# A change to a kernel

A Trainium2 kernel in raw Bass. Each change is traced through the code before it is run; then its result is given, and at the end why.

## The inputs

From the reference program:

~~~python
D_MODEL = 1024
BATCH = 1
SEQ = 1024
DEPTH = 2
GRID_W = 64
CTX_LEN = 256
HEAD_DIM = 64
EPS = 1e-6
A_HEADS = 8
A_KV_HEADS = 2
A_GROUP = A_HEADS // A_KV_HEADS
A_Q = A_HEADS * HEAD_DIM
A_KV = A_KV_HEADS * HEAD_DIM
A_IN = A_Q + 2 * A_KV
Q_BLOCK = 128
ROPE_THETA = 10000.0
ROPE_FREQS = HEAD_DIM // 4
B_GROUPS = 8
B_CH = 64
B_WIDTH = B_GROUPS * B_CH
CHUNK = 128
C_HEADS = 8
C_W = C_HEADS * HEAD_DIM
NA_MAX_ROWS = 8
NA_COLS = 16
D_CH = 512
CONV_W = 31
MIX_WIDTH = A_Q + B_WIDTH
EVEN_IN = A_IN + 2 * B_WIDTH
ODD_IN = 3 * C_W + 2 * D_CH
N_EVEN = (DEPTH + 1) // 2
N_ODD = DEPTH // 2
N_EXPERTS = 16
N_GROUPS = 4
EXPERTS_PER_GROUP = N_EXPERTS // N_GROUPS
TOPK_GROUPS = 1
TOP_K = 2
D_EXPERT = 512
MOE_BLOCK = 256
kernel_name = 'hybrid_flow_backbone'
~~~

The reference program's inputs, by name, type and shape:

~~~text
x: float32 [1, 1024, 1024]
c: float32 [1, 1024]
ctx: float32 [1, 256, 1024]
c_ctx: float32 [1024]
router_w: float32 [1024, 16]
router_b: float32 [16]
ada_w: float32 [2, 1024, 6144]
ada_b: float32 [2, 6144]
norm1_g: float32 [2, 1024]
norm2_g: float32 [2, 1024]
ev_w_in: float32 [1, 1024, 1792]
ev_w_out: float32 [1, 1024, 1024]
a_q_norm: float32 [1, 64]
a_k_norm: float32 [1, 64]
b_v_norm: float32 [1, 512]
b_ws: float32 [1, 8, 128, 128]
b_bs: float32 [1, 8, 128]
od_w_in: float32 [1, 1024, 2560]
od_w_out: float32 [1, 1024, 1024]
c_q_norm: float32 [1, 64]
c_k_norm: float32 [1, 64]
c_rpb: float32 [1, 8, 15, 31]
d_dw: float32 [1, 31, 512]
d_dw_b: float32 [1, 512]
d_ln_g: float32 [1, 512]
d_ln_b: float32 [1, 512]
moe_w_gate: float32 [2, 16, 1024, 512]
moe_w_up: float32 [2, 16, 1024, 512]
moe_w_down: float32 [2, 16, 512, 1024]
~~~

## The kernel

This version passes the check below. Parts that the changes do not touch are left out, as marked.

~~~python
from contextlib import ExitStack
import numpy as np
import concourse.bass as bass
from concourse import mybir
F32 = mybir.dt.float32
F32R = mybir.dt.float32r
I32 = mybir.dt.int32
ALU = mybir.AluOpType
ACT = mybir.ActivationFunctionType
AX = mybir.AxisListType
P = 128
D = 1024
KD = D // P
SEQ, CTX = 1024, 256
LT, CT = SEQ // P, CTX // P
NT = LT + CT
HD = 64
GRID_W = 64
# ... lines 19 to 21 left out
BW = 512
# ... lines 23 to 36 left out
def bc(ap, dim, n):
    v = ap.unsqueeze(dim)
    shape = list(v.shape)
    shape[dim] = n
# ... lines 41 to 48 left out
class Phase:
    def __init__(self, nc, name):
        self.nc, self.name, self.ctx, self.sems = nc, name, ExitStack(), []
    def __enter__(self):
        self.ctx.__enter__()
        return self
    def __exit__(self, *a):
        if self.sems:
            self.nc.clear_and_free_semaphores(self.sems)
            self.nc.all_engine_barrier()
        return self.ctx.__exit__(*a)
    def sb(self, name, shape, dt=F32):
        return self.ctx.enter_context(self.nc.sbuf_tensor(f"{self.name}_{name}", shape, dt))
    def alias(self, name, other, shape, dt=F32):
        at = self.nc.lookup_mloc(other).addr
        return self.nc.alloc_sbuf_tensor_at(f"{self.name}_{name}", shape, dt, offset=at)
    def ps(self, name, shape, dt=F32):
        return self.ctx.enter_context(self.nc.psum_tensor(f"{self.name}_{name}", shape, dt))
    def sem(self, name):
        self.sems.append(self.nc.alloc_semaphore(f"{self.name}_{name}"))
        return self.sems[-1]
def as_f32(ap):
    return ap.bitcast(F32)
class ModulationPart:
    COLS = 2 * D
    def __init__(self, ph, k, l, ada_w, ada_b, ring, sets=(0, 1, 2)):
        nc = ph.nc
        self.sets, self.units = sets, len(sets) * KD
        self.nc, self.k, self.l, self.ada_w, self.ada_b, self.RING = nc, k, l, ada_w, ada_b, ring
        self.w = [ph.sb(f"mod_w{i}", [P, self.COLS]) for i in range(ring)]
        self.bias = ph.sb("mod_bias", [P, len(sets), 512])
        self.row = ph.sb("mod_row", [P, len(sets), 512])
        self.acc = [ph.ps(f"mod_acc{s}", [P, 512]) for s in sets]
        self.b_in = ph.sem("mod_b_in")
        self.w_in = [ph.sem(f"mod_w_in{i}") for i in range(ring)]
        self.w_used, self.row_ready, self.stored = ph.sem("mod_w_used"), ph.sem("mod_row_ready"), ph.sem("mod_stored")
# ... lines 85 to 91 left out
    def load(self, eng, a=0, b=None):
# ... lines 93 to 120 left out
def modulation(nc, k, c, c_ctx, ada_w, ada_b, weights):
    with Phase(nc, "mod") as ph:
        part = ModulationPart(ph, k, 0, ada_w, ada_b, 4)
# ... lines 124 to 160 left out
class NormStage:
    def __init__(self, ph, k, l, tiles, src_of, two_streams):
        nc = ph.nc
        self.nc, self.k, self.l, self.tiles, self.src_of = nc, k, l, tiles, src_of
        self.n = len(tiles)
        self.nv = 2 if two_streams else 1
        self.x = [ph.sb(f"x{p}", [P, D]) for p in range(2)]
        self.junk = ph.sb("junk", [P, D], mybir.dt.bfloat16)
        self.ss = ph.sb("ss", [P, 2])
        self.ms = ph.sb("ms", [P, 2])
        self.rstd = ph.sb("rstd", [P, 2])
        self.hf = ph.sb("hf", [P, KD, P])
        self.hi = [ph.sb(f"hi{p}", [P, KD, P], F32R) for p in range(2)]
        self.lo = [ph.sb(f"lo{p}", [P, KD, P], F32R) for p in range(2)]
        self.cols = ph.sb("cols", [P, 3, self.nv, KD])
        self.gain = ph.sb("gain", [P, KD])
        self.col_rows = ph.sb("col_rows", [(2 * self.nv + 1) * KD, P])
        self.pt = [ph.ps(f"pt{h}", [P, 4, P]) for h in range(2)]
        s = ph.sem
        self.x_in = [s("x_in0"), s("x_in1")]
        self.cols_in, self.cols_turned, self.cols_copied, self.cols_ready = s("cols_in"), s("cols_turned"), s("cols_copied"), s("cols_ready")
        self.sq_done, self.ms_done, self.rstd_done, self.xn_done = s("sq_done"), s("ms_done"), s("rstd_done"), s("xn_done")
        self.pt_full, self.hf_ready, self.hi_done, self.lo_done = s("pt_full"), s("hf_ready"), s("hi_done"), s("lo_done")
        self.tile_used = None
    def load_columns(self, sp):
        k, l = self.k, self.l
        for v in range(self.nv):
            for j, what in enumerate((SH1, SC1)):
                at = (2 * v + j) * KD
# ... lines 190 to 255 left out
    def round_hi(self, act, i):
# ... lines 257 to 259 left out
        self.nc.scalar.activation(self.hi[i % 2][:, :, :], self.hf[:, :, :], ACT.Copy).then_inc(self.hi_done, 1)
# ... lines 261 to 264 left out
    def product(self, out, i, w_hi, w_lo, cols):
        a, b = cols
        hi, lo = self.hi[i % 2], self.lo[i % 2]
# ... lines 268 to 272 left out
    def first_products(self, pe, w, outs):
        hi, lo = self.hi[0], self.lo[0]
# ... lines 275 to 282 left out
class CombinedNorm(NormStage):
    def __init__(self, ph, k, l, tiles, src_of):
        NormStage.__init__(self, ph, k, l, tiles, src_of, True)
        self.gate = ph.sb("gate", [P, D])
        self.y = [[ph.sb(f"y{j}{p}", [P, D]) for p in range(2)] for j in range(2)]
        s = ph.sem
        self.gate_in, self.summed, self.gated = s("gate_in"), s("summed"), s("gated")
        self.weighed, self.mixed = s("weighed"), s("mixed")
        self.y_in = [[s(f"y_in{j}{p}") for p in range(2)] for j in range(2)]
        self.stored = [s(f"stored{p}") for p in range(2)]
    def load_gate(self, sp, v):
        if v:
            sp.wait_ge(self.gated, LT)
        sp.dma_start(self.gate[:, :], self.k.mod_d[0, v, G2 * D:(G2 + 1) * D].partition_broadcast(P)).then_inc(self.gate_in, 16)
    def gather(self, pool, i):
        p = i % 2
        if i >= 2:
            pool.wait_ge(self.xn_done, i - 1)
            pool.wait_ge(self.stored[p], 16 * (i // 2))
# ... lines 302 to 318 left out
    def store(self, sp, i):
        sp.wait_ge(self.summed, i + 1)
        sp.dma_start(self.k.x_d[i * P:(i + 1) * P, :], self.y[1][i % 2][:, :]).then_inc(self.stored[i % 2], 16)
# ... lines 322 to 326 left out
            act.wait_ge(self.ms_done, i - 1)
        self.nc.scalar.activation(self.junk[:, :], self.y[1][i % 2][:, :], ACT.Square,
                                  accum_out=self.ss[:, i % 2:i % 2 + 1]).then_inc(self.sq_done, 1)
    def scale(self, dve, i):
        dve.wait_ge(self.rstd_done, i + 1)
# ... lines 332 to 343 stand in the diff
        self.hi_done, self.lo_done = ph.sem(f"{name}_hi_done"), ph.sem(f"{name}_lo_done")
    def load(self, sp, a=0, b=None):
        for i, (c, h) in list(enumerate(self.pieces))[a:b]:
            if i >= self.RAW:
                sp.wait_ge(self.lo_done, i - self.RAW + 1)
            sp.dma_start(self.raw[i % self.RAW][:, :], self.src_of(c)[:, h * self.half:(h + 1) * self.half]
                         ).then_inc(self.raw_in[i % self.RAW], 16)
    def round_hi(self, act, a=0, b=None):
        for i, (c, h) in list(enumerate(self.pieces))[a:b]:
            act.wait_ge(self.raw_in[i % self.RAW], 16 * (i // self.RAW + 1))
            self.nc.scalar.activation(self.hi[:, c, h * self.half:(h + 1) * self.half], self.raw[i % self.RAW][:, :],
                                      ACT.Copy).then_inc(self.hi_done, 1)
    def rest_lo(self, dve, a=0, b=None):
        for i, (c, h) in list(enumerate(self.pieces))[a:b]:
            s = slice(h * self.half, (h + 1) * self.half)
            dve.wait_ge(self.hi_done, i + 1)
            self.nc.vector.tensor_tensor(self.lo[:, c, s], self.raw[i % self.RAW][:, :], as_f32(self.hi[:, c, s]),
                                         ALU.subtract).then_inc(self.lo_done, 1)
    def wait_all(self, pe):
        pe.wait_ge(self.lo_done, len(self.pieces))
def even_weights(ph, w_in):
    return SplitWeights(ph, "w", KD, A_IN + 2 * BW, lambda i: w_in[i * P:(i + 1) * P, :], ring=2)
def project_even(nc, k, w, q_norm, k_norm, v_norm, ws, bs, rope):
    with Phase(nc, "pe") as ph:
# ... lines 368 to 397 left out
        S = {x: ph.sem(x) for x in (
            "small_in bs_in rope_ready ws_ready gemm_q gemm_kv gemm_u gemm_v sq_q stat_q rqk_done qn_done v_copied "
            "r1_done r2_done q_ready k_ready q_out0 q_out1 kT_full kT_hi kT_done u_done vz_done sqv_done statv_done rv_done "
            "vn_done mix_full m_ready m_out0 m_out1 chain_v chain_p").split()}
# ... lines 402 to 404 left out
        with nc.Block() as block:
# ... lines 406 to 416 left out
            def _(act):
                act.dma_start(tk[:, :, :, :], rope).then_inc(S["small_in"], 16)
                for g, src in ((gq, q_norm), (gk, k_norm)):
                    act.dma_start(g[:, 0, :], src.partition_broadcast(P)).then_inc(S["small_in"], 16)
# ... lines 421 to 501 left out
            def _(dve):
# ... lines 503 to 506 left out
                for g in range(2):
                    dve.wait_ge(S["ws_ready"], g + 1)
                    src = (ps_q, ps_u)[g]
# ... lines 510 to 513 left out
                for i in range(NT + 1):
# ... lines 515 to 556 left out
                    if i:
# ... lines 558 to 567 left out
                        nc.vector.tensor_tensor(k.k0_both[HD:P, :, bass.ts(j, P)],
                                                ps_kT[HD:P, 0:2 * P].rearrange("p (g t) -> p g t", g=2),
                                                as_f32(kT_hi[HD:P, :, :]), ALU.subtract).then_inc(S["kT_done"], 1)
# ... lines 571 to 577 left out
            def _(pe):
# ... lines 579 to 602 left out
                for j in range(NT):
# ... lines 604 to 606 left out
                    if j == 0:
                        ns.transposes(pe, 1)
                        ns.first_products(pe, w, ((ps_q[:, :], (0, 512), S["gemm_q"]), (ps_kv[:, 0:256], (512, 768), S["gemm_kv"]),
                                                  (ps_u[:, :], (768, 1280), S["gemm_u"]), (ps_v[:, :], (1280, 1792), S["gemm_v"])))
                        continue
                    ns.product(ps_q[:, :], j, w.hi, w.lo, (0, 512)).then_inc(S["gemm_q"], 1)
# ... lines 613 to 616 left out
                    ns.product(ps_kv[:, 0:256], j, w.hi, w.lo, (512, 768)).then_inc(S["gemm_kv"], 1)
# ... lines 618 to 620 left out
                    ns.product(ps_u[:, :], j, w.hi, w.lo, (768, 1280)).then_inc(S["gemm_u"], 1)
                    if j:
                        pe.wait_ge(S["vz_done"], j)
                    ns.product(ps_v[:, :], j, w.hi, w.lo, (1280, 1792)).then_inc(S["gemm_v"], 1)
                finish(NT - 1)
def conv_weights(ph, w_in, o):
# ... lines 627 to 638 stand in the diff
def project_tiles(nc, k, w, o, dw, dw_b, ln_g, ln_b):
    CC = o.CC
    with Phase(nc, "pc") as ph:
        tiles = list(range(NT))
# ... lines 643 to 647 left out
        S = {x: ph.sem('conv_' + x) for x in (
            "taps_in taps_full taps_ready cols_in zero_ready gemm_a gemm_g sg_done y_ready yT_full yT_done").split()}
        h_out = [ph.sem(f"h_out{p}") for p in range(2)]
        ns.tile_used = S["gemm_g"]
        with nc.Block() as block:
            @block.sync
            def _(sp):
# ... lines 655 to 658 left out
                o.w_qk.load(sp, 0, 2)
                ns.store(sp, 0)
                for i in range(NT):
# ... lines 662 to 666 left out
                    for n, src in enumerate((ns.hi, ns.lo)):
                        sp.dma_start(k.hT_d[i, n], as_f32(src[i % 2][:, :, :])).then_inc(h_out[i % 2], 16)
                    if i + 1 < LT:
                        o.w_qk.load(sp, 2 * i + 2, 2 * i + 4)
# ... lines 671 to 674 left out
                    if 2 <= i < 5:
                        sp.dma_start(o.cols[:, i - 2, :], (dw_b, ln_g, ln_b)[i - 2].rearrange("(c p) -> p c", p=P),
                                     allow_slow_non_contiguous=True).then_inc(S["cols_in"], 16)
                for p in range(2):
                    sp.wait_ge(ns.stored[p], 16 * NT // 2)
# ... lines 680 to 763 left out
            def _(pe):
# ... lines 765 to 782 left out
                for j in range(1, LT):
# ... lines 784 to 786 left out
                    ns.product(ps_g[:, :], j, w.hi, w.lo, (BW, 2 * BW)).then_inc(S["gemm_a"], 1)
                    transpose_y(j - 1)
                    ns.product(ps_a[:, :], j, w.hi, w.lo, (0, BW)).then_inc(S["gemm_g"], 1)
                transpose_y(LT - 1)
                ns.transposes(pe, NT - 1)
def project_heads(nc, k, w, o, q_norm, k_norm):
    H = BW // HD
    QT, CC = o.QT, o.CC
    NQ = SEQ // QT
    DIAG = {2: 6, 3: 5, 4: 5, 5: 5, 6: 5, 7: 5}
    with Phase(nc, "po") as ph:
        w_v = o.w_in[:, 2 * BW:3 * BW]
        wv_hi, wv_lo = w.hi[:, :, 0:BW], w.lo[:, :, 0:BW]
        wv_raw = [ph.sb(f"wv_raw{i}", [P, BW]) for i in range(2)]
        h_hi, h_lo = ([w.hi[:, :, BW + 2 * P * s + P * n:BW + 2 * P * s + P * (n + 1)] for s in range(2)] for n in range(2))
        acc = ph.alias("acc", w.lo, [P, KD, 2 * BW])[:, :, BW:2 * BW]
# ... lines 803 to 811 left out
        mean_w, eps = ph.sb("mean_w", [P, P]), ph.sb("eps", [P, 1])
        ps_q, ps_k, ps_v, ps_kT, ps_qT = (ph.ps(f"ps_{x}", [P, BW]) for x in ("q", "k", "v", "kT", "qT"))
        ps_c, ps_mu, ps_var = (ph.ps(f"ps_{x}", [P, QT]) for x in ("c", "mu", "var"))
        mu_bank, var_bank = (ps_mu, ps_c), (ps_var, ps_q)
        S = {x: ph.sem('head_' + x) for x in (
# ... lines 817 to 822 stand in the diff
            return 16 * (5 * min(j, LT) + 3 * max(j - LT, 0))
        def first(j):
            return 0 if j < LT else BW
        def per_head(ap):
            return ap.rearrange("p (h d) -> p h d", d=HD)
        def part(q):
            return acc.rearrange("p (c q) t -> p q c t", q=NQ)[:, q]
        with nc.Block() as block:
            @block.sync
            def _(sp):
                def load(j):
                    if j >= 2:
                        sp.wait_ge(S["gemm_v"], j - 1)
                    for n, dst in enumerate((h_hi, h_lo)):
                        sp.dma_start(as_f32(dst[j % 2]), k.hT_d[j, n]).then_inc(h_in[j % 2], 16)
                def store(j):
                    t = slice(j * P, (j + 1) * P)
                    sp.wait_ge(S["kT_done"], j + 1)
                    sp.wait_ge(S["v_copied"], j + 1)
                    parts = [(k.kh_d, k_hi), (k.kl_d, k_lo)]
                    if j < LT:
                        sp.wait_ge(S["qT_done"], j + 1)
                        parts += [(k.qh_d, q_hi), (k.ql_d, q_lo)]
                    for dst, src in parts:
                        sp.dma_start(dst[:, t].rearrange("(c p) t -> p c t", p=P), as_f32(src[:, :, :])).then_inc(S["head_out"], 16)
                    sp.dma_start(k.v_d[t, :], v[:, :]).then_inc(S["head_out"], 16)
                load(0)
                for n, src in enumerate((q_norm, k_norm)):
                    sp.dma_start(gains[:, n, :], src.partition_broadcast(P)).then_inc(S["gains_in"], 16)
# ... lines 852 to 854 left out
                    sp.dma_start(wv_raw[c % 2][:, :], w_v[c * P:(c + 1) * P, :]).then_inc(wv_in[c % 2], 16)
                    if c == 1:
                        load(1)
                for j in range(NT):
# ... lines 859 to 869 stand in the diff
                    act.wait_ge(S["prod_full"], 1)
                    nc.scalar.activation(acc[:, q, :], ps_c[:, :], ACT.Identity, bias=o.cols[:, 0, 0:1]).then_inc(S["prod_done"], 1)
                def square(q):
                    act.wait_ge(S["centred"], q + 1)
                    if q:
                        act.wait_ge(S["var_full"], q)
                    nc.scalar.activation(csq[:, :, :], part(q), ACT.Square).then_inc(S["squared"], 1)
# ... lines 877 to 879 left out
                def silu(q):
                    act.wait_ge(S["normed"], q + 1)
                    for c in range(CC):
                        nc.scalar.activation(acc[:, 2 * c + q, :], acc[:, 2 * c + q, :], ACT.Silu, bias=o.cols[:, 2, c:c + 1],
                                             scale=o.cols[:, 1, c:c + 1]).then_inc(S["silu_done"], 1)
# ... lines 885 to 888 left out
                for j in range(NT):
# ... lines 890 to 893 left out
                    if j < LT:
                        act.wait_ge(S["gemm_q"], j + 1)
                        nc.scalar.activation(sq[:, 0:BW], ps_q[:, :], ACT.Square).then_inc(S["sq_done"], 1)
                    act.wait_ge(S["gemm_k"], j + 1)
# ... lines 898 to 904 left out
                    if j:
                        act.wait_ge(S["head_out"], stored(j))
# ... lines 907 to 918 left out
            def _(pool):
                nc.gpsimd.memset(mean_w[:, :], 1.0 / BW).then_inc(S["consts"], 1)
                nc.gpsimd.memset(eps[:, :], EPS).then_inc(S["consts"], 1)
                for c in range(KD):
                    pool.wait_ge(S["wv_hi"], c + 1)
                    nc.gpsimd.tensor_tensor(wv_lo[:, c, :], wv_raw[c % 2][:, :], as_f32(wv_hi[:, c, :]), ALU.subtract).then_inc(S["wv_lo"], 1)
# ... lines 925 to 937 left out
            def _(dve):
                steps = [(t, c) for t in range(CONV) for c in range(CC)]
                done = [0]
                def convolve(n):
                    for t, c in steps[done[0]:done[0] + n]:
                        n = NQ if c else 1
                        dst, src = acc[:, 2 * c:2 * c + n, :], o.yT[:, c, t:t + n * QT].rearrange("p (q t) -> p q t", q=n)
# ... lines 945 to 1003 left out
            def _(pe):
# ... lines 1005 to 1015 left out
                def product(out, j, w_hi, w_lo, a, by_chunk=False):
                    hi, lo = h_hi[j % 2], h_lo[j % 2]
# ... lines 1018 to 1070 left out
class EvenPlan:
    def __init__(self):
        self.tiles = [0, 1, 2, LT, 3, 4, 5, LT + 1, 6, 7]
        self.steps, self.first, self.last = [], {}, {}
        for i, tile in enumerate(self.tiles):
            for g in range(2):
                self.first[i, g] = len(self.steps)
                self.steps += [(i, g, kt) for kt in self.key_tiles(i)]
                self.last[i, g] = len(self.steps) - 1
        self.events, self.banks, self.drains = [], {}, {}
        self.next_bank, self.uses = 0, [0, 0, 0]
        nt = len(self.tiles)
        for what in self.prepare(0):
            self.event(*what)
        for u in range(2):
            self.event('scores', u)
        for i in range(nt):
            a, b = self.first[i, 0], self.last[i, 1] + 1
            side = self.side_work(i)
            for u in range(a, b):
                for what in [x for at, x in side if self.step_of(at, x, b - a) == u - a]:
                    self.event(*what)
                if u + 2 < len(self.steps):
                    self.event('scores', u + 2)
                self.event('values', u)
                if u in (self.last[i, 0], self.last[i, 1]):
                    self.event('drain', i, self.steps[u][1])
        for _, what in self.finish(nt - 1):
            self.event(*what)
# ... lines 1100 to 1136 left out
class BiasRows:
    PART = 4
    NP = GRID_W // PART
    def __init__(self, rpbs, skews):
        self.rpbs, self.skews = rpbs, skews
    def place(self, ph, k):
        self.nc, self.k = ph.nc, k
        self.bias = [ph.sb(f"bias_rows{i}", [8 * 15, P]) for i in range(2)]
        self.skew = [ph.sb(f"skew{i}", [8 * 15, self.PART, P]) for i in range(2)]
        self.rows = [ph.sb(f"rows{i}", [8 * 15, self.PART, P]) for i in range(2)]
        self.zeroed, self.bias_in, self.made = ph.sem("rows_zeroed"), ph.sem("rows_bias_in"), ph.sem("rows_made")
        self.copied = ph.sem("rows_copied")
        self.skew_in = [ph.sem(f"rows_skew_in{p}") for p in range(2)]
        self.out = [ph.sem(f"rows_out{p}") for p in range(2)]
    def load_skew(self, pool, n):
        i, part = divmod(n, self.NP)
# ... lines 1153 to 1163 left out
    def mask(self, pool, n):
        i, part = divmod(n, self.NP)
# ... lines 1166 to 1177 left out
    def tables(self, o):
        out, k = [], self.k
        for h in range(8):
            for half in range(2):
                s = slice(half * GRID_W, (half + 1) * GRID_W)
                for dst, r0, n in ((k.inner_d[o, h, s, :], (3, 4)[o], 8), (k.edge_d[o, h, s, 0, :], (5, 1)[o] - half, 10),
                                   (k.edge_d[o, h, s, 1, :], (1, 5)[o] - half, 10)):
                    src = bass.AP(k.rows_d.tensor, ((o * 8 + h) * 15 + r0) * GRID_W * P + P // 2 - 1,
                                  [[P - 1, GRID_W], [GRID_W * P, n], [1, GRID_W]])
                    out.append((dst.rearrange("p (s c) -> p s c", s=n), src))
        return out
    def copy(self, eng, n):
# ... lines 1190 to 1193 left out
        dst, src = self.tables(o)[m]
# ... lines 1195 to 1197 left out
def attend_even(nc, k, w_out, bias_rows):
# ... lines 1199 to 1201 left out
    with Phase(nc, "at0") as ph:
# ... lines 1203 to 1229 left out
        S = {n: ph.sem(n) for n in (
            "q_in m_in x_in rows_in rows_ready rw_in rw_hi_done rw_ready ones_ready copied scored exp_done valued drained q_hi q_lo max_done "
            "nmx_zero nmx_done shifted summed aT_ready a_hi a_lo m_hi g_full tmp_ready x_added x_stored sq_done ms_done rstd_done "
            "n_scaled h_ready h_stored h_hi router_full router_copied router_turned router_done zero_ready zeroed").split()}
# ... lines 1234 to 1248 left out
        with nc.Block() as block:
            @block.sync
            def _(sp):
# ... lines 1252 to 1266 left out
                for n, (c, half) in enumerate(w.pieces):
                    if n >= w.RAW:
                        sp.wait_ge(w.lo_done, n - w.RAW + 1)
                    dst, src = w.raw[n % w.RAW], w_rows(c)
# ... lines 1271 to 1396 left out
            def _(dve):
                def split_w(a, b):
                    for n in range(a, b):
                        c, half = w.pieces[n]
                        cols = slice(half * 512, (half + 1) * 512)
# ... lines 1402 to 1406 left out
                for ev in plan.events:
# ... lines 1408 to 1424 left out
                    elif what == 'max':
                        n, pieces = ev[2], plan.max_pieces(i)
                        heads, c, _, size = pieces[n]
# ... lines 1428 to 1430 left out
                        src = ps[:, :, :].rearrange("p c t -> p (c t)")[:, 0:len(heads) * size]
# ... lines 1432 to 1490 left out
            def _(pe):
# ... lines 1492 to 1502 left out
                for ev in plan.events:
# ... lines 1504 to 1511 left out
                    elif what == 'max':
                        heads, _, a, size = plan.max_pieces(i)[ev[2]]
# ... lines 1514 to 1557 left out
                    elif what == 'out':
# ... lines 1559 to 1567 left out
                        cols = slice(half * 512, (half + 1) * 512)
                        split_product(ps_g[:, :], aT_hi, aT_lo, w.hi, w.lo, cols).then_inc(S["g_full"], 1)
# ... lines 1570 to 1576 left out
                    elif what == 'router':
# ... lines 1578 to 1582 left out
                        split_product(ps_g[0:NE, 0:P], rw_hi, rw_lo, hT_hi, hT_lo, slice(0, P)).then_inc(S["router_full"], 1)
# ... lines 1584 to 1586 left out
class OddPlan:
    def __init__(self):
        self.units = [(h, g) for h in range(8) for g in range(2)]
        self.steps, self.first, self.last = [], {}, {}
        for u, (h, g) in enumerate(self.units):
            self.first[u] = len(self.steps)
            local = self.local(g)
            self.steps += [(u, LT, 0, 4)] + local[:3] + [(u, LT + 1, 0, 4)] + local[3:]
            self.steps[self.first[u]:] = [(u, *s[1:]) for s in self.steps[self.first[u]:]]
            self.last[u] = len(self.steps) - 1
        self.events, self.banks = [], {}
        self.next_bank, self.uses = 0, [0, 0]
        self.added, n = {}, 0
        for s, (u, kt, c0, c1) in enumerate(self.steps):
            if kt < LT:
                n += 1
            self.added[s] = n
        for j in range(4):
            self.event('max', 0, j)
        self.event('shift', 0)
        for s in range(2):
            self.event('scores', s)
        nu = len(self.units)
        for u in range(nu):
            for s in range(self.first[u], self.last[u] + 1):
                at = s - self.first[u]
                for j in [j for j, turn in enumerate((0, 0, 1, 2)) if u + 1 < nu and turn == at]:
                    self.event('max', u + 1, j)
                if u and self.units[u - 1][0] % 2:
                    if 2 <= at < 6:
                        self.event('invert', u - 1, at - 2)
                    if at == 6:
                        self.event('normal', u - 1)
                if u + 1 < nu and at == 4:
                    self.event('shift', u + 1)
                if s % 4 == 3 and s // 4 < 16:
                    self.event('weights', s // 4)
                if s + 2 < len(self.steps):
                    self.event('scores', s + 2)
                self.event('values', s)
            self.event('drain', u)
        for c in range(4):
            self.event('invert', nu - 1, c)
        self.event('normal', nu - 1)
# ... lines 1631 to 1633 left out
    def table(self, g, kt, c0):
        t0 = 2 * (4 * g + c0 - kt)
        if kt in ((2, 3), (4, 5))[g]:
            return 'edge', t0 + (6, 2)[g]
        return 'inner', t0 + 4
    def event(self, what, *a):
        if what in ('max', 'shift'):
            b = self.next_bank
            self.banks[(what, *a)] = (b, self.uses[b])
# ... lines 1643 to 1659 stand in the diff
        mx = [ph.sb(f"mx{g}", [P, 4, 2]) for g in range(2)]
        nmx = ph.sb("nmx", [P, 4 + P])
        sums, total = ph.sb("sums", [P, 2, 512]), ph.sb("total", [P, 2, 512])
        a = ph.sb("a", [P, 512])
# ... lines 1664 to 1666 left out
        S = {n: ph.sem(n) for n in ("filled filled_pool nmx_done shifted scored added exp_done valued drained inverted a_ready a_hi a_lo").split()}
        bias_in, qk_in, rest_in = ([ph.sem(f"{n}{p}") for p in range(2)] for n in ("bias_in", "qk_in", "rest_in"))
# ... lines 1669 to 1671 left out
            b, n = plan.banks[(what, *x)]
            eng.wait_ge(t_full[b], n + 1)
            return ps_t[b], t_read[b]
        def emptied(eng, what, *x):
# ... lines 1676 to 1711 stand in the diff
                    act.dma_start(vo[h][:, :, h, :], k.v_d.rearrange("(t p) (h d) -> h p t d", p=P, d=HD)[h]).then_inc(rest_in[h], 16)
                for ev in plan.events:
                    what, i = ev[0], ev[1]
                    if what == 'scores':
# ... lines 1716 to 1719 left out
                        if kt < LT:
                            act.wait_ge(S["added"], plan.added[s])
                            src = sb[(plan.added[s] - 1) % 2]
                        else:
                            act.wait_ge(S["scored"], s + 1)
                            src = ps_s[s % 2]
                        nc.scalar.activation(pT[s % 3][:, 0:n], src[:, 0:n], ACT.Exp).then_inc(S["exp_done"], 1)
                    elif what == 'shift':
                        h, g = units[i]
                        ps, read = full(act, *ev)
                        nc.scalar.activation(qr[h % 2][HD:HD + 1, g * 512:(g + 1) * 512], ps[0:1, 0:512], ACT.Copy).then_inc(read, 1)
                    elif what == 'weights':
                        w.round_hi(act, i, i + 1)
                    elif what == 'drain':
# ... lines 1734 to 1737 left out
                        own, other = slice((h % 2) * HD, (h % 2 + 1) * HD), slice((1 - h % 2) * HD, (2 - h % 2) * HD)
                        nc.scalar.activation(sums[own, g, :], ps_o[g][other, :], ACT.Copy)
                        nc.scalar.activation(total[own, g, :], ps_o[g][own, :], ACT.Copy).then_inc(S["drained"], 1)
                        if g == 1 and h + 2 < 8:
                            act.dma_start(vo[h % 2][:, :, h % 2, :], k.v_d.rearrange("(t p) (h d) -> h p t d", p=P, d=HD)[h + 2]
                                          ).then_inc(rest_in[h % 2], 16)
                    elif what == 'normal':
                        h, g = units[i]
                        act.wait_ge(S["a_ready"], h // 2 * 2 + g + 1)
                        nc.scalar.activation(k.a_hi[:, h // 2, g * 512:(g + 1) * 512], a[:, :], ACT.Copy).then_inc(S["a_hi"], 1)
            @block.gpsimd
            def _(pool):
                def load_w(n):
                    c, half = w.pieces[n]
                    pool.dma_start(w.raw[n % w.RAW][:, :], w.src_of(c)[:, half * w.half:(half + 1) * w.half]).then_inc(w.raw_in[n % w.RAW], 16)
# ... lines 1753 to 1756 left out
                for ev in plan.events:
                    what, i = ev[0], ev[1]
                    if what == 'weights':
                        c, half = w.pieces[i]
                        cols = slice(half * w.half, (half + 1) * w.half)
# ... lines 1762 to 1767 left out
                    elif what == 'normal':
# ... lines 1769 to 1771 left out
                        if n > 1:
                            pool.wait_ge(S["a_lo"], n - 1)
                            pool.wait_ge(S["a_hi"], n - 1)
                        nc.gpsimd.tensor_tensor(a[:, :], total[:, g, :], sums[:, g, :], ALU.mult).then_inc(S["a_ready"], 1)
                        pool.wait_ge(S["a_hi"], n)
                        c = slice(g * 512, (g + 1) * 512)
                        nc.gpsimd.tensor_tensor(k.a_lo[:, h // 2, c], a[:, :], as_f32(k.a_hi[:, h // 2, c]), ALU.subtract).then_inc(S["a_lo"], 1)
            @block.vector
            def _(dve):
                for p in range(2):
                    nc.vector.memset(as_f32(k1[p][HD:HD + 1, :]), 1.0).then_inc(S["filled"], 1)
                    nc.vector.memset(inner[p][:, 10 * GRID_W:], 0.0).then_inc(S["filled"], 1)
                    for half, (first, last) in enumerate(((8, 10), (0, 1))):
                        s = slice(half * GRID_W, (half + 1) * GRID_W)
                        nc.vector.memset(inner[p][s, first * GRID_W:last * GRID_W], -BIG).then_inc(S["filled"], 1)
                    nc.vector.memset(inner[p][GRID_W:P, 9 * GRID_W:10 * GRID_W], -BIG).then_inc(S["filled"], 1)
                    for half, (first, last) in enumerate(((9, 10), (0, 2))):
                        s = slice(half * GRID_W, (half + 1) * GRID_W)
                        nc.vector.memset(innerT[p][s, first * GRID_W:last * GRID_W], -BIG).then_inc(S["filled"], 1)
# ... lines 1791 to 1899 left out
def output_odd(nc, k, w):
    tiles = range(LT)
    with Phase(nc, "ou1") as ph:
# ... lines 1903 to 1916 left out
        S = {n: ph.sem(n) for n in (
            "rows_in rows_ready rw_in rw_hi_done rw_ready m_hi m_lo g_full tmp_ready x_added sq_done ms_done rstd_done n_scaled h_ready "
            "h_full h_hi h_lo router_full router_copied router_turned router_done").split()}
        m_in, x_in, x_out, h_out = ([ph.sem(f"{n}{p}") for p in range(2)] for n in ("m_in", "x_in", "x_out", "h_out"))
        with nc.Block() as block:
# ... lines 1922 to 2036 left out
            def _(pe):
# ... lines 2038 to 2060 left out
                for i in tiles:
                    p, t = i % 2, slice(i * P, (i + 1) * P)
                    for half in range(2):
                        cols = slice(half * 512, (half + 1) * 512)
                        if i >= 2:
                            pe.wait_ge(S["tmp_ready"], 2 * (i - 2) + half + 1)
                        for c in range(KD):
                            if c == 4:
                                pe.wait_ge(S["m_lo"], i + 1)
                            hi, lo = (k.a_hi[:, c, t], k.a_lo[:, c, t]) if c < 4 else (m_hi[p][:, c - 4, :], m_lo[p][:, c - 4, :])
# ... lines 2071 to 2084 left out
def moe(nc, k, keep, l, t, nt):
# ... lines 2086 to 2088 left out
    with Phase(nc, f"mw{l}") as ph:
        raw = RawWeights(ph, t['moe_w_gate'][l], t['moe_w_up'][l], t['moe_w_down'][l])
        route(nc, k, l, nt, raw, t['k_lower'], t['k_count'], t['k_token'], t['ada_w'], t['ada_b'])
        experts(nc, k, l, raw, nt)
class RawWeights:
    def __init__(self, ph, w_gate, w_up, w_down):
        self.gate, self.up, self.down = w_gate, w_up, w_down
        self.gu = [ph.sb(f"gu{p}", [P, KD, 2 * F]) for p in range(2)]
        self.d = ph.sb("d", [P, KF, D])
        self.gu_in, self.d_in = [ph.sem(f"gu_in{p}") for p in range(2)], ph.sem("d_in")
# ... lines 2099 to 2105 left out
def route(nc, k, l, nt, raw, lower, count, token, ada_w, ada_b):
    with Phase(nc, f"ro{l}") as ph:
        aff, sel = ph.sb("aff", [P, nt, NE]), ph.sb("sel", [P, nt, NE])
        bias = ph.sb("bias", [P, NE])
        low = ph.sb("low", [P, P])
# ... lines 2111 to 2121 left out
        before = ph.sb("before", [P, nt, NE])
# ... lines 2123 to 2129 left out
        consts_in, bias_in, aff_done, chain_v = ph.sem("consts_in"), ph.sem("bias_in"), ph.sem("aff_done"), ph.sem("chain_v")
# ... lines 2131 to 2133 left out
        part = ModulationPart(ph, k, 1, ada_w, ada_b, 12) if l == 0 else None
# ... lines 2135 to 2248 left out
def experts(nc, k, l, raw, nt):
    most = max_blocks(nt)
    with Phase(nc, f"ex{l}") as ph:
# ... lines 2252 to 2255 left out
        at, nil = (ph.sb(x, [P, 1], I32) for x in ("at", "nil"))
# ... lines 2257 to 2265 left out
        S = {n: ph.sem(n) for n in "slots_in slots_float slots_full slots_ready at_ready x_in g_full gu_full silu_done h_ready h_full h_hi h_lo x_hi gu_hi_done gu_ready d_hi_done d_ready y_out".split()}
# ... lines 2267 to 2286 left out
        def per_block(eng, e, turn):
            count, first = block_range(eng, e)
# ... lines 2289 to 2560 left out
def constants():
# ... lines 2562 to 2573 left out
    for query, key in ((col, col + x - (P // 2 - 1)), (col + x - (P // 2 - 1), col)):
        first = np.clip(query - 8, 0, GRID_W - 16)
# ... lines 2576 to 2581 left out
def build(nc, t, out, stop=None):
    k = Kit()
    k.norm1_g, k.norm2_g, k.router_w, k.router_b = t['norm1_g'], t['norm2_g'], t['router_w'], t['router_b']
    def dram(name, shape, dt=F32):
# ... lines 2586 to 2595 left out
    k.kh_d, k.kl_d = dram("kh_d", [BW, NT * P]), dram("kl_d", [BW, NT * P])
    k.qh_d, k.ql_d = dram("qh_d", [BW, SEQ]), dram("ql_d", [BW, SEQ])
    k.v_d = dram("v_d", [NT * P, BW])
    k.hT_d = dram("hT_d", [NT, 2, P, KD, P])
    k.rows_d = dram("rows_d", [2, 8, 15, GRID_W, P])
    k.edge_d, k.inner_d = dram("edge_d", [2, 8, P, 2, 10 * GRID_W]), dram("inner_d", [2, 8, P, 8 * GRID_W])
# ... lines 2602 to 2607 left out
    with ExitStack() as ctx:
# ... lines 2609 to 2621 left out
        with ExitStack() as keep:
            k.k0_both = keep.enter_context(nc.sbuf_tensor("k0_both", [P, 2, NT * P], F32R))
            k.v0 = keep.enter_context(nc.sbuf_tensor("v0", [P, NT, A_KV], F32))
            with Phase(nc, "pw") as ph:
# ... lines 2626 to 2633 left out
            attend_even(nc, k, t['ev_w_out'][0], BiasRows((t['c_rpb'][0], t['k_rpb_back'][0]), t['k_skew']))
        if stop == 'at0':
            return k
        with ExitStack() as keep:
# ... lines 2638 to 2658 stand in the diff
    return k
def kernel(**inputs):
    import concourse.bacc as bacc
    from concourse.bass_utils import run_bass_kernel_spmd
    nc = bacc.Bacc("TRN2", target_bir_lowering=False, num_devices=1)
    arrays, t = {}, {}
    back = {'k_rpb_back': np.ascontiguousarray(np.asarray(inputs['c_rpb'])[:, :, ::-1, ::-1])}
    for name, a in [(n, np.ascontiguousarray(inputs[n])) for n in _INS] + list(constants().items()) + list(back.items()):
        arrays[f"in_{name}"] = a
        t[name] = nc.dram_tensor(f"in_{name}", a.shape, mybir.dt.from_np(a.dtype), kind="ExternalInput").ap()
    out = nc.dram_tensor("out_0", (1, SEQ, D), F32, kind="ExternalOutput").ap()
# ... lines 2670 to 2672 left out
~~~

## The check

Each version is built for the chip and then run in the instruction-level simulator with its race detector on. The run must end, and the outputs must be finite and agree with the reference within bounds. A version can fail by a data race, a semaphore race, a deadlock, NaN or inf, wrong values, a read of memory that it has not written, or a refusal by the build. The simulator fills memory that was never written with NaN and refuses most reads of bytes that still belong to an earlier tile.

## Change 1, to the kernel above

~~~diff
--- before.py
+++ after.py
@@ -332,12 +332,12 @@
         self.nc.vector.tensor_scalar(self.x[i % 2][:, :], self.y[1][i % 2][:, :], self.rstd[:, i % 2:i % 2 + 1], None,
                                      ALU.mult).then_inc(self.xn_done, 1)
 class SplitWeights:
-    def __init__(self, ph, name, chunks, cols, src_of, raw=None, ring=2):
+    def __init__(self, ph, name, chunks, cols, src_of, raw=None, ring=2, hi=None):
         self.RAW = ring
         self.nc, self.cols, self.src_of = ph.nc, cols, src_of
         self.half = cols // 2
         self.pieces = [(c, h) for c in range(chunks) for h in range(2)]
-        self.hi = ph.sb(f"{name}_hi", [P, chunks, cols], F32R)
+        self.hi = ph.sb(f"{name}_hi", [P, chunks, cols], F32R) if hi is None else hi
         self.lo = ph.sb(f"{name}_lo", [P, chunks, cols], F32R)
         self.raw = raw or [ph.sb(f"{name}_raw{i}", [P, self.half]) for i in range(self.RAW)]
         self.raw_in = [ph.sem(f"{name}_raw_in{i}") for i in range(self.RAW)]
@@ -627,12 +627,58 @@
     raw = ph.alias("raw", o.w_qk.lo, [P, 8, BW])
     return SplitWeights(ph, "w", KD, 2 * BW, lambda i: w_in[i * P:(i + 1) * P, 3 * BW:5 * BW],
                         raw=[raw[:, i, :] for i in range(8)], ring=8)
+class HeadBuffers:
+    SHAPES = (("kb", [P, NT * P], F32R), ("qb", [P, SEQ], F32R), ("edge", [P, 2, 10 * GRID_W], F32),
+              ("inner", [P, 10 * GRID_W + CT * P], F32), ("qr", [P, SEQ], F32R), ("k1", [P, NT * P], F32R),
+              ("edgeT", [P, 2, 10 * GRID_W], F32), ("innerT", [P, 10 * GRID_W], F32))
+    LOADS = 12
+    def __init__(self, place):
+        for name, shape, dt in self.SHAPES:
+            t = place(name, shape, dt)
+            if name == "kb":
+                self.kb = t
+            elif name == "qb":
+                self.qb = t
+            elif name == "edge":
+                self.edge = t
+            elif name == "inner":
+                self.inner = t
+            elif name == "qr":
+                self.qr = t
+            elif name == "k1":
+                self.k1 = t
+            elif name == "edgeT":
+                self.edgeT = t
+            else:
+                self.innerT = t
+    def load_qk(self, sp, k, h, sem):
+        r = slice(h * HD, (h + 1) * HD)
+        for dst, src in ((self.qb[0:HD, :], k.qh_d), (self.qb[HD:P, :], k.qh_d), (self.kb[0:HD, :], k.kh_d), (self.kb[HD:P, :], k.kl_d)):
+            sp.dma_start(as_f32(dst), src[r, :]).then_inc(sem, 16)
+    def load_rest(self, sp, k, h, sem):
+        r = slice(h * HD, (h + 1) * HD)
+        sp.dma_start(as_f32(self.qr[0:HD, :]), k.ql_d[r, :]).then_inc(sem, 16)
+        sp.dma_start(as_f32(self.k1[0:HD, :]), k.kh_d[r, :]).then_inc(sem, 16)
+    def load_tables(self, sp, k, h, o, sem):
+        inner, edge = ((self.inner, self.edge), (self.innerT, self.edgeT))[o]
+        for half in range(2):
+            s, a = slice(half * GRID_W, (half + 1) * GRID_W), (o + half) * GRID_W
+            sp.dma_start(inner[s, a:a + 8 * GRID_W], k.inner_d[o, h, s, :]).then_inc(sem, 16)
+        sp.dma_start(edge[:, :, :], k.edge_d[o, h]).then_inc(sem, 16)
+def overlay(nc, name, at):
+    where = [at]
+    def place(part, shape, dt):
+        t = nc.alloc_sbuf_tensor_at(f"{name}_{part}", shape, dt, offset=where[0])
+        where[0] += 4 * int(np.prod(shape[1:]))
+        return t
+    return place
 class OddShared:
     QT = 4 * P
     CC = BW // P
-    def __init__(self, ph, w_in):
+    def __init__(self, ph, w_in, low):
         self.w_in = w_in
-        self.w_qk = SplitWeights(ph, "w_qk", KD, 2 * BW, lambda i: w_in[i * P:(i + 1) * P, 0:2 * BW])
+        self.w_qk = SplitWeights(ph, "w_qk", KD, 2 * BW, lambda i: w_in[i * P:(i + 1) * P, 0:2 * BW],
+                                 hi=ph.alias("w_qk_hi", low, [P, KD, 2 * BW], F32R))
         self.yT = ph.sb("yT", [P, self.CC, SEQ + 2 * HALO])
         self.taps = ph.sb("taps", [P, self.CC, CONV])
         self.cols = ph.sb("cols", [P, 3, self.CC])
@@ -817,6 +863,8 @@
             "gains_in gemm_q gemm_k gemm_v sq_done sums_done stat_done r_done qk_done q_ready k_ready v_copied kT_full kT_hi kT_done "
             "qT_full qT_hi qT_done head_out wv_hi wv_lo consts diag_ready conv_done prod_full prod_done mu_full centred squared "
             "var_full var_ready root_done normed silu_done stored").split()}
+        head = k.first_head
+        head_in = ph.sem("head_in")
         h_in = [ph.sem(f"h_in{p}") for p in range(2)]
         wv_in = [ph.sem(f"wv_in{p}") for p in range(2)]
         def stored(j):
@@ -859,11 +907,18 @@
                     if j + 2 < NT:
                         load(j + 2)
                     store(j)
+                sp.wait_ge(S["gemm_q"], LT)
+                sp.wait_ge(S["gemm_k"], NT)
+                sp.wait_ge(S["head_out"], stored(NT))
+                head.load_qk(sp, k, 0, head_in)
+                head.load_tables(sp, k, 0, 0, head_in)
+                head.load_rest(sp, k, 0, head_in)
+                head.load_tables(sp, k, 0, 1, head_in)
                 for q in range(NQ):
                     sp.wait_ge(S["silu_done"], CC * (q + 1))
                     sp.dma_start(k.mT_d.rearrange("(c p) t -> p c t", p=P)[:, :, q * QT:(q + 1) * QT], part(q)).then_inc(S["stored"], 16)
                 sp.wait_ge(S["stored"], 16 * NQ)
-                sp.wait_ge(S["head_out"], stored(NT))
+                sp.wait_ge(head_in, 16 * head.LOADS)
             @block.scalar
             def _(act):
                 def take(q):
@@ -1643,17 +1698,15 @@
             self.uses[b] += 1
             self.next_bank = 1 - b
         self.events.append((what, *a))
-def attend_odd(nc, k, w):
+def attend_odd(nc, k, w, first):
     plan = OddPlan()
     units, steps = plan.units, plan.steps
     with Phase(nc, "at1") as ph:
-        kb, k1 = ([ph.sb(f"{n}{p}", [P, NT * P], F32R) for p in range(2)] for n in ("kb", "k1"))
-        qb, qr = ([ph.sb(f"{n}{p}", [P, SEQ], F32R) for p in range(2)] for n in ("qb", "qr"))
+        heads = [first, HeadBuffers(ph.sb)]
+        kb, k1, qb, qr = [x.kb for x in heads], [x.k1 for x in heads], [x.qb for x in heads], [x.qr for x in heads]
+        edge, edgeT = [x.edge for x in heads], [x.edgeT for x in heads]
+        inner, innerT = [x.inner for x in heads], [x.innerT for x in heads]
         vo = [ph.sb(f"vo{p}", [P, NT, 2, HD]) for p in range(2)]
-        edge = [ph.sb(f"edge{p}", [P, 2, 10 * GRID_W]) for p in range(2)]
-        edgeT = [ph.sb(f"edgeT{p}", [P, 2, 10 * GRID_W]) for p in range(2)]
-        inner = [ph.sb(f"inner{p}", [P, 10 * GRID_W + CT * P]) for p in range(2)]
-        innerT = [ph.sb(f"innerT{p}", [P, 10 * GRID_W]) for p in range(2)]
         sb = [ph.sb(f"sb{i}", [P, 512]) for i in range(2)]
         pT = [ph.sb(f"pT{i}", [P, 512]) for i in range(3)]
         junk = [ph.sb(f"junk{i}", [P, 10 * GRID_W + CT * P]) for i in range(2)]
@@ -1676,36 +1729,29 @@
             b, n = plan.banks[(what, *x)]
             eng.wait_ge(t_read[b], n + 1)
         def bias_ready(eng, h):
-            eng.wait_ge(bias_in[h % 2], 16 * 3 * (h // 2 + 1))
+            if h:
+                eng.wait_ge(bias_in[h % 2], 16 * 3 * (h // 2 + h % 2))
         def qk_ready(eng, h):
-            eng.wait_ge(qk_in[h % 2], 16 * 4 * (h // 2 + 1))
+            if h:
+                eng.wait_ge(qk_in[h % 2], 16 * 4 * (h // 2 + h % 2))
         def rest_ready(eng, h):
-            eng.wait_ge(rest_in[h % 2], 16 * 6 * (h // 2 + 1))
+            eng.wait_ge(rest_in[h % 2], 16 * (6 * (h // 2) + (6 if h % 2 else 1)))
         with nc.Block() as block:
             @block.sync
             def _(sp):
-                def tables(h, o, edges, inners, first, sem):
-                    p = h % 2
-                    for half in range(2):
-                        s, a = slice(half * GRID_W, (half + 1) * GRID_W), (first + half) * GRID_W
-                        sp.dma_start(inners[p][s, a:a + 8 * GRID_W], k.inner_d[o, h, s, :]).then_inc(sem[p], 16)
-                    sp.dma_start(edges[p][:, :, :], k.edge_d[o, h]).then_inc(sem[p], 16)
-                for h in range(8):
-                    p = h % 2
+                for h in range(1, 8):
+                    p, b = h % 2, heads[h % 2]
                     if h >= 2:
                         sp.wait_ge(S["nmx_done"], 2 * (h - 2) + 2)
-                        tables(h, 0, edge, inner, 0, bias_in)
+                        b.load_tables(sp, k, h, 0, bias_in[p])
                         sp.wait_ge(S["scored"], plan.last[2 * (h - 2) + 1] + 1)
-                    r = slice(h * HD, (h + 1) * HD)
-                    for dst, src in ((qb[p][0:HD, :], k.qh_d), (qb[p][HD:P, :], k.qh_d), (kb[p][0:HD, :], k.kh_d), (kb[p][HD:P, :], k.kl_d)):
-                        sp.dma_start(as_f32(dst), src[r, :]).then_inc(qk_in[p], 16)
+                    b.load_qk(sp, k, h, qk_in[p])
                     if h < 2:
-                        tables(h, 0, edge, inner, 0, bias_in)
-                    sp.dma_start(as_f32(qr[p][0:HD, :]), k.ql_d[r, :]).then_inc(rest_in[p], 16)
-                    sp.dma_start(as_f32(k1[p][0:HD, :]), k.kh_d[r, :]).then_inc(rest_in[p], 16)
+                        b.load_tables(sp, k, h, 0, bias_in[p])
+                    b.load_rest(sp, k, h, rest_in[p])
                     if h >= 2:
                         sp.wait_ge(S["added"], plan.added[plan.last[2 * (h - 2) + 1]])
-                    tables(h, 1, edgeT, innerT, 1, rest_in)
+                    b.load_tables(sp, k, h, 1, rest_in[p])
             @block.scalar
             def _(act):
                 for h in range(2):
@@ -2638,21 +2684,24 @@
             moe(nc, k, keep, 0, t, NT)
             if stop == 'moe0':
                 return k
-            with Phase(nc, "cv") as shared:
-                o = OddShared(shared, t['od_w_in'][0])
-                with Phase(nc, "cw") as ph:
-                    w = conv_weights(ph, t['od_w_in'][0], o)
-                    project_tiles(nc, k, w, o, t['d_dw'][0], t['d_dw_b'][0], t['d_ln_g'][0], t['d_ln_b'][0])
-                    project_heads(nc, k, w, o, t['c_q_norm'][0], t['c_k_norm'][0])
-        if stop == 'po':
-            return k
-        with Phase(nc, "ow") as ph:
-            w = SplitWeights(ph, "w", KD, D, lambda i: t['od_w_out'][0][i * P:(i + 1) * P, :])
-            k.a_hi, k.a_lo = (ph.sb(n, [P, 4, SEQ], F32R) for n in ("a_hi", "a_lo"))
-            attend_odd(nc, k, w)
-            output_odd(nc, k, w)
-        if stop == 'at1':
-            return k
+            with Phase(nc, "hd") as hd:
+                k.low = hd.sb("low", [P, sum(int(np.prod(s[1:])) for _, s, _ in HeadBuffers.SHAPES)])
+                k.first_head = HeadBuffers(overlay(nc, "head", nc.lookup_mloc(k.low).addr))
+                with Phase(nc, "cv") as shared:
+                    o = OddShared(shared, t['od_w_in'][0], k.low)
+                    with Phase(nc, "cw") as ph:
+                        w = conv_weights(ph, t['od_w_in'][0], o)
+                        project_tiles(nc, k, w, o, t['d_dw'][0], t['d_dw_b'][0], t['d_ln_g'][0], t['d_ln_b'][0])
+                        project_heads(nc, k, w, o, t['c_q_norm'][0], t['c_k_norm'][0])
+                if stop == 'po':
+                    return k
+                with Phase(nc, "ow") as ph:
+                    w = SplitWeights(ph, "w", KD, D, lambda i: t['od_w_out'][0][i * P:(i + 1) * P, :])
+                    k.a_hi, k.a_lo = (ph.sb(n, [P, 4, SEQ], F32R) for n in ("a_hi", "a_lo"))
+                    attend_odd(nc, k, w, k.first_head)
+                    output_odd(nc, k, w)
+                if stop == 'at1':
+                    return k
         with ExitStack() as keep:
             moe(nc, k, keep, 1, t, LT)
             combine(nc, k, 1, LT)
~~~

### Trace

1. The diff, hunk by hunk.
- `SplitWeights`: an optional `hi` replaces the allocation.
- `HeadBuffers` and `overlay`: eight buffers, three loaders, `LOADS = 12`.
- `OddShared`: `w_qk.hi` becomes an alias `w_qk_hi` on `low`.
- `project_heads`: new semaphore `head_in`. Twelve DMAs for head 0 follow three waits. The last wait moves from `head_out` to `head_in`.
- `attend_odd`: parity 0 uses `first`, parity 1 a new `HeadBuffers(ph.sb)`. Thresholds of `bias_in`, `qk_in` and `rest_in` change, and the SP loop starts at h = 1.
- `build`: phase `hd` holds `low` and encloses `cv`, `cw` and `ow`, all inside the `keep` of `moe` 0.

2. Layout of `low`, in elements per partition, with NT*P = 1280, 10*GRID_W = 640 and CT*P = 256.
- kb 0..1280, qb 1280..2304, edge 2304..3584, inner 3584..4480.
- qr 4480..5504, k1 5504..6784, edgeT 6784..8064, innerT 8064..8704.
- The total is 8704 elements, 34816 bytes. Every offset is a multiple of 128 bytes, which meets the element alignment in the Trainium skill, "SBUF — State Buffer".
- `w_qk_hi` is 8 × 1024 = 8192 elements, so it fits and overlaps all eight buffers (innerT only in its first 128 columns).

3. Space. In `cv`, a 32768-byte tile gives way to 34816 bytes, a growth of 2048 bytes. In `ow`, the parity-0 set of 34816 bytes moves out of `at1`, so `attend_odd` is unchanged in total. `output_odd` now carries 34816 more bytes, but without the `at1` tiles. `ow` also stays inside the `keep` given to `moe`. What `keep` holds is left out, so no total can be formed.

4. Do the head loads overwrite `w_qk.hi` while it is still read? The waits are `gemm_q >= LT` (8) and `gemm_k >= NT` (10). `first(j)` and the `if j < LT` guard on the ACT side show q products for 8 tiles and k products for 10. Those values therefore cover the last product of each kind. The PE lines and their `then_inc` are left out. The subtraction that reads `hi` for `lo` precedes any product that uses `lo`. `wv_hi`, `h_hi` and `acc` sit in `w`, not in `w_qk`. The `raw` alias is on `o.w_qk.lo`, which does not move. The two gemm waits close this hazard.

5. Are the DRAM sources complete? `store(j)` issues 4 + 1 DMAs for j < 8 and 2 + 1 for j = 8 and 9. So `stored(NT)` = 16 × (40 + 6) = 736, the full count of `head_out`. The wait stands before the first read of `qh_d`, `ql_d`, `kh_d` and `kl_d`. It also still covers `v_d` before the phase ends, so moving the old final wait loses nothing. `inner_d` and `edge_d` come from `BiasRows` in `at0`, several phase barriers earlier.

6. `head_in`: `load_qk` gives 4, `load_tables` 3, `load_rest` 2 and `load_tables` 3, which makes 12 and 192 = 16 × `LOADS`. The only wait is on the full count, so partial counts cannot meet it. Can the new waits block? `gemm_*` depend on `load(j)`, all issued earlier, the last at j = 7 for tile 9. `head_out` depends on stores already issued. `silu_done` needs nothing from SP after this point in the printed lines. No cycle forms.

7. The destinations of the twelve DMAs are disjoint. qb and kb are split by partition halves. inner gets columns 0..512 on partitions 0..63 and 64..576 on partitions 64..127. innerT gets `a = (1 + half) * 64`, which is 64..576 and 128..640. The old call passed `first` equal to `o` (0,0 and 1,1), so the offsets are unchanged. The sources are F32 and the destinations are F32 tensors or F32 views through `as_f32`, so no cast is asked of the SP queue.

8. `bias_in`, 3 DMAs per head. Parity 0 is now loaded for h = 2, 4, 6.
- h = 2 waits 48 × (1 + 0) = 48, h = 4 waits 96, h = 6 waits 144.
- Parity 1: h = 1 waits 48 × (0 + 1) = 48, h = 3 waits 96, h = 7 waits 48 × 4 = 192.
- Each value equals the total issued up to that head.
- The next load on the same semaphore waits `nmx_done >= 2 * (h - 2) + 2`, a wait that is unchanged.

9. `qk_in`, 4 DMAs per head: h = 2 waits 64, h = 6 waits 192, h = 1 waits 64, h = 7 waits 256. These match the issued counts. Head 0 needs no wait, because `sp.wait_ge(head_in, 192)` precedes the `all_engine_barrier` in the exit of `po`.

10. `rest_in`: SP gives 2 + 3 = 5 per head and ACT gives the `vo` load, 6 in all.
- Parity 0: head 0 has only the `vo[0]` load, and the wait is 16 × (0 + 1) = 16. h = 2 waits 16 × 7 = 112, and h = 6 waits 16 × 19 = 304.
- Parity 1: h = 1 waits 96, h = 7 waits 16 × 24 = 384. Both agree with the old formula.

Can head 2's increments meet the wait at 16? The Trainium skill, "DMA: Bandwidth & Descriptors", warns that two DMAs in flight on one semaphore can fill a count. Head 2's `load_rest` is issued after `scored >= plan.last[1] + 1`, and its `vo` load after the drain of unit (0, 1). The old wait at 96 had the same successors behind these same gates, so only the constant moved. Where `rest_ready` is called is left out.

11. Memsets on the parity-0 buffers now follow the loads instead of running beside them. Do they destroy loaded data?
- `k1[HD:HD + 1]` is partition 64, and the load covers 0..63.
- inner, half 0: columns 512..640. Half 1: 0..64 and 576..640. The tail from 640 is zeroed.
- innerT, half 0: 576..640. Half 1: 0..128.
- None meets a range of step 7. innerT half 0, columns 0..64, has no printed writer. A read there would have met unwritten memory in the passing version, so it is either unread or filled in the left-out lines.

12. Are new names written before their first read? `head_qb` and `head_kb` are fully written by DMA. `head_edge` and `head_edgeT` are whole loads. `qr` rows 0..63 are loaded and row 64 is written by the `shift` copy. `w_qk_hi` is written by `round_hi` under its own name before the products read it. `low` is never accessed in the printed lines and only reserves the bytes until `hd` exits, after `output_odd`. `cv` and `ow` allocate while `low` is live, so nothing else lands there.

13. Weighing. The counts on `head_in`, `bias_in`, `qk_in` and `rest_in` all match what is issued. The riskiest new access is the set of head-0 DMAs writing over `w_qk_hi` and reading `kh_d` and `qh_d`. It is closed by `sp.wait_ge(S["gemm_q"], LT)`, `sp.wait_ge(S["gemm_k"], NT)` and `sp.wait_ge(S["head_out"], stored(NT))`. The residual risk is SBUF space, from 2048 extra bytes in `cv` and from `keep` staying open through `ow`, which the printed lines cannot settle. The forecast is a pass.

Verdict before the run: it passes the check (chance of passing: 72 in 100).

### Result

The version passed the check. It also gave the right result on a Trainium2 chip.

## Why change 1 passed

A near version read memory that it had not written, or went out of bounds:

~~~text
RuntimeError: Attempt to read data for sbuf tensor at_head_qb_13998 (id: 233) accessed memory that's potentially conflicting with
  - po_head_qb_12302 (line 671, 
~~~

From that version to this one:

~~~diff
--- before.py
+++ after.py
@@ -864,5 +864,5 @@
             "qT_full qT_hi qT_done head_out wv_hi wv_lo consts diag_ready conv_done prod_full prod_done mu_full centred squared "
             "var_full var_ready root_done normed silu_done stored").split()}
-        head = HeadBuffers(overlay(nc, "po_head", nc.lookup_mloc(k.low).addr))
+        head = k.first_head
         head_in = ph.sem("head_in")
         h_in = [ph.sem(f"h_in{p}") for p in range(2)]
@@ -2687,4 +2687,5 @@
             with Phase(nc, "hd") as hd:
                 k.low = hd.sb("low", [P, sum(int(np.prod(s[1:])) for _, s, _ in HeadBuffers.SHAPES)])
+                k.first_head = HeadBuffers(overlay(nc, "head", nc.lookup_mloc(k.low).addr))
                 with Phase(nc, "cv") as shared:
                     o = OddShared(shared, t['od_w_in'][0], k.low)
@@ -2698,5 +2699,5 @@
                     w = SplitWeights(ph, "w", KD, D, lambda i: t['od_w_out'][0][i * P:(i + 1) * P, :])
                     k.a_hi, k.a_lo = (ph.sb(n, [P, 4, SEQ], F32R) for n in ("a_hi", "a_lo"))
-                    attend_odd(nc, k, w, HeadBuffers(overlay(nc, "at_head", nc.lookup_mloc(k.low).addr)))
+                    attend_odd(nc, k, w, k.first_head)
                     output_odd(nc, k, w)
                 if stop == 'at1':
~~~

Head 0 is loaded late in `project_heads` (phase `po`) and read in `attend_odd` (phase `at1`), at an address taken from `k.low`. The hand-over holds because `k.first_head = HeadBuffers(overlay(nc, "head", ...))` is built once. Both `head = k.first_head` and `attend_odd(nc, k, w, k.first_head)` use that object, so the DMA writes and the later reads go through the same tensors.

The near version called `overlay` twice at the same address, as `"po_head"` and `"at_head"`. The DMAs wrote `po_head_qb_12302`, and attention read `at_head_qb_13998`, which nothing had written for head 0, since the SP loop starts at h = 1. The message names that pair. The rule comes from the check and the message: most reads are refused while the bytes belong to another tensor. Both overlays have equal offsets, so the bytes were likely right on a chip (not run).

The other alias, `w_qk_hi`, is written by `round_hi` under its own name before it is read. Overwriting it is guarded by `gemm_q >= LT` and `gemm_k >= NT`. The sources are guarded by `stored(NT)` = 16 × 46 = 736, and `head_in` reaches 16 × 12 = 192 before the phase barrier.

The trace in hindsight. The forecast was right. Step 12 decided it by asking whether "`head_qb` and `head_kb`" are written under the name later read, the point where the near version failed. It did not quote the single `k.first_head` line, and step 13 ranked the `w_qk_hi` overwrite as riskiest instead.

Several steps rested on left-out lines. Step 3 lacked the contents of `keep`, step 4 the PE increments of `gemm_q` and `gemm_k`, step 10 the callers of `rest_ready`, and step 11 the writer of innerT half 0, columns 0..64. The pass settles these doubts for the build and the simulator: the space fits, no race was reported, and no unwritten read occurred.

To carry over. When a load is moved into an earlier phase through a tensor placed at a fixed address, check that the writer and the later reader use the same tensor object, since the simulator refuses most reads through a second placement at equal offsets that was not itself written. Also check that the last reader of the earlier alias is waited for before the load.
